# A change to a kernel

A Trainium2 kernel in Tile. Each change is traced through the code before it is run; then its result is given, and at the end why.

## The inputs

From the reference program:

~~~python
D_MODEL = 1024
BATCH = 1
SEQ = 512
DEPTH = 2
CHUNK = 64
EPS = 1e-6
A_HEADS = 4
A_WIDTH = D_MODEL
A_HEAD_DIM = A_WIDTH // A_HEADS
CONV_WIDTH = 4
B_HEADS = 8
B_WIDTH = D_MODEL
B_HEAD_DIM = B_WIDTH // B_HEADS
SB_BLOCK = 128
POOL_WINDOWS = (2, 4, 8, 16)
C_GROUPS = len(POOL_WINDOWS)
C_WIDTH = 2 * D_MODEL
C_GROUP_DIM = C_WIDTH // C_GROUPS
N_EVEN = (DEPTH + 1) // 2
N_ODD = DEPTH // 2
EVEN_SPLITS = [A_WIDTH] * 5 + [A_HEADS] * 2 + [B_WIDTH] * 4
EVEN_IN = sum(EVEN_SPLITS)
EVEN_OUT = A_WIDTH + B_WIDTH
ODD_IN = 2 * C_WIDTH
kernel_name = "hybrid_mlstm_stickbreak_pool_trunk"
_drawn_inputs = setup_inputs
def setup_inputs(seed: int = 0) -> dict:
    key = jax.random.key(seed)
    ks = jax.random.split(key, 14)
    f32 = jnp.float32
    x = jax.random.normal(ks[0], (BATCH, SEQ, D_MODEL), f32)
    pre_norm_g = 1.0 + 0.02 * jax.random.normal(ks[1], (DEPTH, D_MODEL), f32)
    post_norm_g = 1.0 + 0.02 * jax.random.normal(ks[2], (DEPTH, D_MODEL), f32)
    w_in_ab = jax.random.normal(ks[3], (N_EVEN, D_MODEL, EVEN_IN), f32) * D_MODEL ** -0.5
    conv_qk = jax.random.normal(ks[4], (N_EVEN, CONV_WIDTH, 2 * A_WIDTH), f32) * CONV_WIDTH ** -0.5
    bias_i = 0.1 * jax.random.normal(ks[5], (N_EVEN, A_HEADS), f32)
    bias_f = 3.0 + 3.0 * jax.random.uniform(ks[6], (N_EVEN, A_HEADS), f32)
    head_norm_g = 1.0 + 0.02 * jax.random.normal(ks[7], (N_EVEN, A_WIDTH), f32)
    w_out_ab = jax.random.normal(ks[8], (N_EVEN, EVEN_OUT, D_MODEL), f32) * EVEN_OUT ** -0.5
    w_in_c = jax.random.normal(ks[9], (N_ODD, D_MODEL, ODD_IN), f32) * D_MODEL ** -0.5
    pool_w = jax.random.normal(ks[10], (N_ODD, C_GROUPS, C_GROUP_DIM, C_GROUP_DIM), f32) * C_GROUP_DIM ** -0.5
    pool_scale = 1.0 + 0.1 * jax.random.normal(ks[11], (N_ODD, C_WIDTH), f32)
    w_out_c = jax.random.normal(ks[12], (N_ODD, C_WIDTH, D_MODEL), f32) * C_WIDTH ** -0.5
    return {"x": x, "pre_norm_g": pre_norm_g, "post_norm_g": post_norm_g,
            "w_in_ab": w_in_ab, "conv_qk": conv_qk, "bias_i": bias_i, "bias_f": bias_f,
            "head_norm_g": head_norm_g, "w_out_ab": w_out_ab,
            "w_in_c": w_in_c, "pool_w": pool_w, "pool_scale": pool_scale, "w_out_c": w_out_c}
def setup_inputs(seed=0):
    import zlib
    import numpy as np
    out = dict(_drawn_inputs(seed))
    spreads = {}
    factors = {'post_norm_g': 2.75, 'bias_i': 8.0, 'head_norm_g': 4.288}
    for name, (base, spread) in spreads.items():
        noise = np.random.default_rng([zlib.crc32(name.encode()), seed]).standard_normal(out[name].shape)
        drawn = base * np.exp(spread * noise) if base else spread * noise
        out[name] = __import__('jax').numpy.asarray(drawn.astype(out[name].dtype))
    for name, factor in factors.items():
        out[name] = (out[name] * factor).astype(out[name].dtype)
    return out
~~~

## The kernel

This version passes the check below.

~~~python
from contextlib import ExitStack
import concourse.bass as bass
import concourse.tile as tile
from concourse import mybir
from concourse.masks import make_identity
F32 = mybir.dt.float32
F32R = mybir.dt.float32r
AF = mybir.ActivationFunctionType
ALU = mybir.AluOpType
PSUM = bass.MemoryType.PSUM
DRAM = bass.MemoryType.DRAM
NOSYNC = mybir.DependencyInfo(mybir.DependencyClass.NoSync, mybir.DependencyReason.DATA)
P = 128
S = 512
D = 1024
NB = S // P
NWARM = 12
WIDE = 4 * 264
EVEN = tuple(range(8, 16)) + tuple(range(8))
EVEN2 = EVEN[12:] + EVEN[:12]
ODD = tuple(range(16))
ODD2 = ODD[12:] + ODD[:12]
EPS = 1e-6
HA, HB = 4, 8
WINDOWS = (2, 4, 8, 16)
QA, KA, VA, OA, ZA, GI = 0, 1024, 2048, 3072, 4096, 5120
QB, KB, VB, ZB = 5128, 6152, 7176, 8200
ROW = (0, 512, 896, 1152)
EN = 1280
TABLE = {AF.Silu: "silu_and_others", AF.Sigmoid: "sigmoid_and_others",
         AF.Exp: "natural_log_exp_and_others", AF.Ln: "natural_log_exp_and_others",
         AF.Sqrt: "sqrt_and_others"}
def body(nc, tc, x, pre_g, post_g, w_in, conv, b_i, b_f, hn_g, w_out, w_in_c, pool_w,
         pool_scale, w_out_c, out):
    V, A, G, T = nc.vector, nc.scalar, nc.gpsimd, nc.tensor
    base = tc.tile_pool(name="base", bufs=1)
    psum = tc.tile_pool(name="psum", bufs=1, space=PSUM)
    dram = tc.tile_pool(name="dram", bufs=1, space=DRAM)
    with base as base, psum as psum, dram as dram:
        def bank(tag, bufs, name):
            return psum.tile([P, 512], F32, tag=tag, bufs=bufs, name=name)
        def pj(name): return bank("pj", 2, name)
        def sc(name): return bank("sc", 2, name)
        def ac(name): return bank("ac", 2, name)
        def xa(name): return bank("xa", 1, name)
        def xb(name): return bank("xb", 1, name)
        table = {"ins": None, "set": None}
        def link(i):
            if table["ins"] is not None:
                tc.add_manual_dep(i.ins, table["ins"].name, NOSYNC, reason="table order")
            table["ins"] = i.ins
        def act(dst, src, func, **kw):
            if table["set"] != TABLE[func]:
                table["set"] = TABLE[func]
                link(A.preload_act_table_set(TABLE[func]))
            link(A.activation(dst, src, func, **kw))
        low = {}
        def behind(i, name):
            tc.add_manual_dep(i.ins, low[name].ins.name, NOSYNC, reason="order of splits")
        def split(src, hi, lo):
            A.activation(hi, src, AF.Copy)
            return V.tensor_tensor(lo, src, hi.bitcast(F32), op=ALU.subtract)
        def whl(name):
            return (base.tile([P, WIDE], F32R, tag="wh", bufs=4, name=f"wh_{name}"),
                    base.tile([P, WIDE], F32R, tag="wl", bufs=4, name=f"wl_{name}"))
        def load(parts, a, n, name):
            w32 = base.tile([P, 8 * WIDE // 4], F32, tag="w32", bufs=2, name=f"w32_{name}")
            w = w32[:, :a * n].rearrange("p (a n) -> p a n", a=a)
            for eng, dst, src in parts(w):
                eng.dma_start(dst, src.rearrange("(a p) n -> p a n", p=P))
            return w
        def halves(w, name, into=None):
            a, n = w.shape[1], w.shape[2]
            wh, wl = (t[:, :a * n].rearrange("p (a n) -> p a n", a=a) for t in (into or whl(name)))
            low[name] = split(w, wh, wl)
            return wh, wl
        def mm3(dst, lhs, rhs, first, last, **kw):
            (ah, al), (bh, bl) = lhs, rhs
            T.matmul(dst, lhsT=ah, rhs=bh, start=first, stop=False, **kw)
            T.matmul(dst, lhsT=ah, rhs=bl, start=False, stop=False, **kw)
            T.matmul(dst, lhsT=al, rhs=bh, start=False, stop=last, **kw)
        hTh = base.tile([P, 8, S], F32R, name="hTh")
        hTl = base.tile([P, 8, S], F32R, name="hTl")
        cT = base.tile([P, NB, HA], F32, name="cT")
        xr = x[0].rearrange("(a p) d -> p a d", p=P)
        ydr = dram.tile([P, 16, S], F32, name="ydr")
        scope, opening = ExitStack(), ExitStack()
        at = scope.enter_context(tc.tile_pool(name="att", bufs=1))
        first = opening.enter_context(tc.tile_pool(name="first", bufs=1))
        xt0 = [first.tile([P, D], F32, name=f"xt0{i}") for i in range(4)]
        xs0 = [first.tile([P, D], F32, name=f"xs0{i}") for i in range(2)]
        gain0 = first.tile([P, D], F32, name="gain0")
        for n in range(2):
            nc.sync.dma_start(xt0[0][:, n * 512:n * 512 + 512], xr[:, 0, n * 512:n * 512 + 512])
        nc.sync.dma_start(gain0, pre_g[0].partition_broadcast(P))
        ident = base.tile([P, P], F32, name="ident")
        make_identity(nc, ident)
        warm = xa("warm")
        for i in range(NWARM):
            T.matmul(warm[:, :P], lhsT=ident, rhs=ident, start=True, stop=True)
        ones, neg, tri, mean256 = (base.tile([P, P], F32R, name=n)
                                   for n in ("ones", "neg", "tri", "mean256"))
        one = base.tile([P, P], F32, name="one")
        G.memset(one, 1.0)
        G.tensor_copy(ones, one)
        G.tensor_scalar(neg, one, -1.0, None, op0=ALU.mult)
        G.tensor_scalar(mean256, one, 1.0 / 256.0, None, op0=ALU.mult)
        G.affine_select(one, one, pattern=[[-1, P]], base=0, channel_multiplier=1,
                        compare_op=ALU.is_ge, fill=0.0)
        G.tensor_scalar(tri, one, -1.0, None, op0=ALU.mult)
        eps = base.tile([P, 1], F32, name="eps")
        G.memset(eps, EPS)
        invc = base.tile([P, 16], F32, name="invc")
        for t in range(16):
            G.memset(invc[:, t:t + 1], 1.0 / (t + 1))
        vrow = base.tile([88, P], F32, name="vrow")
        gb = base.tile([4, 2], F32, name="gb")
        vecs = base.tile([P, 88], F32, name="vecs")
        def vectors():
            A.dma_start(vrow[0:64], conv[0].rearrange("k (c p) -> (k c) p", p=P))
            A.dma_start(vrow[64:72], hn_g[0].rearrange("(c p) -> c p", p=P))
            A.dma_start(vrow[72:88], pool_scale[0].rearrange("(c p) -> c p", p=P))
            A.dma_start(gb[:, 0:1], b_i.rearrange("a b -> b a"))
            A.dma_start(gb[:, 1:2], b_f.rearrange("a b -> b a"))
            vps = xa("vps")
            T.transpose(vps[:, :88], vrow, ident[:88, :88])
            V.tensor_copy(vecs, vps[:, :88])
        def cw(k, c): return vecs[:, k * 16 + c:k * 16 + c + 1]
        def hg(c): return vecs[:, 64 + c:65 + c]
        def psc(c): return vecs[:, 72 + c:73 + c]
        def rstd(ss, name):
            q, o = (base.tile([P, 1], F32, tag="rs", bufs=6, name=f"{n}_{name}") for n in "qo")
            act(q, ss, AF.Sqrt, scale=1.0 / D, bias=eps)
            V.reciprocal(o, q)
            return o
        def prenorm(xt, xs, tt, gain, name, parts=1, keep=None):
            ss = base.tile([P, 1], F32, tag="ss", bufs=4, name=f"ss_{name}")
            if parts == 1:
                A.activation(xs, xt, AF.Square, accum_out=ss)
            else:
                s2 = base.tile([P, 2], F32, name=f"s2_{name}")
                for n in range(2):
                    cs = slice(n * 512, n * 512 + 512)
                    A.activation(xs[:, cs], xt[:, cs], AF.Square, accum_out=s2[:, n:n + 1])
                V.tensor_tensor(ss, s2[:, 0:1], s2[:, 1:2], op=ALU.add)
            r = rstd(ss, name)
            for half in range(2):
                hs = slice(half * 512, half * 512 + 512)
                V.scalar_tensor_tensor(xs[:, hs], xt[:, hs], r, gain[:, hs], op0=ALU.mult,
                                       op1=ALU.mult)
                tp = sc(f"tp{half}_{name}")
                for j in range(4):
                    k = half * 4 + j
                    T.transpose(tp[:, j * P:(j + 1) * P], xs[:, k * P:(k + 1) * P], ident)
                dst = (slice(None), slice(half * 4, half * 4 + 4), slice(tt * P, tt * P + P))
                tp = tp.rearrange("p (a n) -> p a n", a=4)
                split(tp, hTh[dst], hTl[dst])
                if keep is not None:
                    A.activation(keep(half), tp, AF.Copy)
        def col_load(src, name):
            w = load(lambda t: [(nc.sync, t, src)], 8, 256, name)
            return [lambda i=i: halves(w[:, :, i * P:i * P + P], f"{name}_{i}") for i in range(2)]
        def col_proj(w, ps, n0=0, n1=S):
            for k in range(8):
                mm3(ps[:, n0:n1], (w[0][:, k], w[1][:, k]),
                    (hTh[:, k, n0:n1], hTl[:, k, n0:n1]), k == 0, k == 7)
        def project2(src, name):
            for i, w in enumerate(col_load(src, name)):
                ps = pj(f"ps_{name}_{i}")
                col_proj(w(), ps)
                yield ps
        def hblock(k, n):
            ix = (slice(None), slice(4 * k, 4 * k + 4), slice(256 * n, 256 * n + 256))
            return hTh[ix], hTl[ix]
        def ws(pool, name): return pool.tile([P, 8, P], F32, tag="ws", bufs=3, name=name)
        def four(t): return t.rearrange("p (a n) -> p a n", a=4)
        def activation_sums(pool, quarter, tile, order=()):
            hs = {"11": hblock(0, 0), "21": hblock(1, 0), "22": hblock(1, 1)}
            b11, b21, b12, b22 = quarter(0, 0), quarter(1, 0), quarter(0, 1), quarter(1, 1)
            made = {}
            for n in ("d3", "d1", "n2", "t4"):
                raw = four(ws(pool, f"raw_{n}").rearrange("p a n -> p (a n)"))
                x, y = {"d3": (b22, b12), "d1": (b11, b12), "n2": (made.get("d3"), b11),
                        "t4": (made.get("n2"), b21)}[n]
                for (cs, p), (_, q) in zip(x, y):
                    if n in ("d3", "d1"):
                        i = V.tensor_tensor(raw[:, :, cs], p, q, op=ALU.subtract)
                    else:
                        i = V.scalar_tensor_tensor(raw[:, :, cs], p, -1.0, q, op0=ALU.mult,
                                                   op1=ALU.subtract)
                    if order:
                        behind(i, order[len(made)])
                made[n] = [(cs, raw[:, :, cs]) for cs, _ in b11]
                hs[n] = [four(tile(f"{n}{e}")) for e in "hl"]
                split(raw, *hs[n])
            return hs
        def strassen2(pool, hs, src, name, dsts, silu=False):
            w = load(lambda t: [(nc.sync, t, src)], 8, 256, name)
            a11, a12, a21, a22 = (w[:, 4 * k:4 * k + 4, m * P:m * P + P]
                                  for m in range(2) for k in range(2))
            sums = [ws(pool, f"ws{i}_{name}") for i in range(2)]
            s1, s2, s3, s4 = sums[0][:, 4:], sums[0][:, :4], sums[1][:, :4], sums[1][:, 4:]
            first = halves(w[:, :, :P], f"{name}_a")
            V.tensor_tensor(s1, a21, a22, op=ALU.add)
            V.tensor_tensor(s2, s1, a11, op=ALU.add)
            second = halves(sums[0], f"{name}_b")
            V.tensor_tensor(s3, a11, a21, op=ALU.add)
            V.tensor_tensor(s4, a12, s2, op=ALU.add)
            third = halves(sums[1], f"{name}_c")
            fourth = halves(a22, f"{name}_d")
            def product(ps, wt, k0, b, start, stop):
                (wh, wl), (bh, bl) = wt, hs[b]
                for k in range(4):
                    mm3(ps, (wh[:, k0 + k], wl[:, k0 + k]), (bh[:, k], bl[:, k]),
                        start and k == 0, stop and k == 3, skip_group_check=True)
            def part(i): return pool.tile([P, 256], F32, tag="part", bufs=3, name=f"pt{i}_{name}")
            pa, pb, pe = (f(f"ps{n}_{name}")[:, :256] for f, n in ((pj, "a"), (xa, "b"), (xb, "e")))
            t1, t2, t5 = part(1), part(2), part(5)
            product(pa, first, 0, "11", True, True)
            A.activation(t1, pa, AF.Copy)
            product(pb, first, 4, "21", True, True)
            V.tensor_tensor(dsts[0][:, :256], pb, t1, op=ALU.add)
            product(pa, second, 0, "n2", False, True)
            A.activation(t2, pa, AF.Copy)
            product(pe, second, 4, "d1", True, True)
            A.activation(t5, pe, AF.Copy)
            product(pa, third, 0, "d3", False, True)
            V.scalar_tensor_tensor(dsts[1][:, 256:], pa, -1.0, t5, op0=ALU.mult, op1=ALU.subtract)
            product(pe, third, 4, "22", False, True)
            V.tensor_tensor(dsts[0][:, 256:], pe, t2, op=ALU.add)
            product(pa, fourth, 0, "t4", False, True)
            if silu:
                act(dsts[0], dsts[0], AF.Silu)
                act(dsts[1][:, 256:], dsts[1][:, 256:], AF.Silu)
                act(dsts[1][:, :256], pa, AF.Silu, scale=-1.0)
            else:
                A.activation(dsts[1][:, :256], pa, AF.Copy, scale=-1.0)
        def qkt(name): return at.tile([P, S], F32R, tag="qk", bufs=11, name=name)
        def tmp(name): return at.tile([P, S], F32, tag="tmp", bufs=7, name=name)
        def phi(name): return at.tile([P, S], F32R, tag="phi", bufs=4, name=name)
        def plo(name): return at.tile([P, S], F32R, tag="plo", bufs=4, name=name)
        def ozt(name): return at.tile([P, S], F32, tag="oz", bufs=7, name=name)
        def vtile(name):
            return (at.tile([P, NB, 256], F32R, tag="vh", bufs=2, name=f"vh_{name}"),
                    at.tile([P, NB, 256], F32R, tag="vl", bufs=2, name=f"vl_{name}"))
        v01 = [vtile(f"vb{h}") for h in range(2)]
        w01, h32 = [], []
        def values01(tt):
            ps = pj(f"psv01_{tt}")
            ts = slice(tt * P, tt * P + P)
            for k in range(8):
                wh, wl = w01[k // 2]
                mm3(ps, (hTh[:, k, ts], hTl[:, k, ts]), (wh[:, k % 2], wl[:, k % 2]),
                    k == 0, k == 7)
            for h in range(2):
                low["v01"] = split(ps[:, 256 * h:256 * h + 256], v01[h][0][:, tt], v01[h][1][:, tt])
        for tt in range(NB):
            h32.append([(tmp, ozt)[i](f"h32_{tt}{i}").rearrange("p (a n) -> p a n", a=4)
                        for i in range(2)])
            prenorm(xt0[tt], xs0[tt % 2], tt, gain0, f"p0{tt}", 1 if tt else 2, h32[tt].__getitem__)
            if tt == 0:
                for i in range(2):
                    if i:
                        nc.sync.dma_start(xt0[1], xr[:, 1])
                    w = load(lambda t: [(nc.sync, t[:, 2 * j:2 * j + 2],
                                         w_in[0, 512 * i + 256 * j:512 * i + 256 * j + 256,
                                              VB:VB + 512]) for j in range(2)], 4, 512, f"v01{i}")
                    w01.extend(halves(w[:, 2 * j:2 * j + 2], f"v01{i}{j}") for j in range(2))
                for t in range(2, NB):
                    nc.sync.dma_start(xt0[t], xr[:, t])
            else:
                values01(tt - 1)
        vectors()
        values01(NB - 1)
        gates = at.tile([P, NB, 8], F32, name="gates")
        rdr = dram.tile([4, EN + S], F32, name="rdr")
        def gate_rows():
            def blk(t): return t.rearrange("p (a n) -> p a n", a=NB)
            f0, ig, b = (ozt(f"gr{i}")[0:4] for i in range(3))
            gr = at.tile([P, EN + S], F32, tag="bc", bufs=1, name="gr")
            rows, en = gr[0:4, :EN], gr[0:4, EN:]
            t1 = gr[0:4, :S]
            ips, fps = sc("ips"), sc("fps")
            for tt in range(NB):
                T.transpose(ips[0:4, tt * P:tt * P + P], gates[:, tt, 0:4], ident)
                T.transpose(fps[0:4, tt * P:tt * P + P], gates[:, tt, 4:8], ident)
            V.tensor_scalar(ig, ips[0:4], gb[:, 0:1], None, op0=ALU.add)
            V.tensor_scalar(f0, fps[0:4], gb[:, 1:2], None, op0=ALU.add)
            A.activation(t1, f0, AF.Abs)
            act(t1, t1, AF.Exp, scale=-1.0)
            act(t1, t1, AF.Ln, bias=1.0)
            V.scalar_tensor_tensor(f0, f0, 0.0, t1, op0=ALU.min, op1=ALU.subtract)
            unit = ones[0:4].bitcast(F32)
            for B in range(NB):
                cs = slice(B * P, B * P + P)
                V.tensor_tensor_scan(b[:, cs], unit, f0[:, cs], 0.0, ALU.mult, ALU.add)
            g, last = f0, [b[:, B * P + P - 1:B * P + P] for B in range(NB)]
            V.tensor_tensor(g, ig, b, op=ALU.subtract)
            cr = blk(ig)
            for B in range(NB):
                V.tensor_scalar(cr[:, B], blk(g)[:, B], last[B], None, op0=ALU.add)
            cps = sc("cps")
            for B in range(NB):
                T.transpose(cps[:, 4 * B:4 * B + 4], cr[:, B], ident[:4, :4])
            V.tensor_copy(cT, cps[:, :16].rearrange("p (a n) -> p a n", a=NB))
            mx = ig
            for B in range(NB):
                cs = slice(B * P, B * P + P)
                V.tensor_tensor_scan(mx[:, cs], g[:, cs], g[:, cs], -1e30, ALU.max, ALU.max)
            m, d, bb = blk(g), blk(ig), blk(b)
            for B in range(NB):
                V.scalar_tensor_tensor(m[:, B], blk(mx)[:, B], 0.0 if B == 0 else m[:, B - 1, 127:128],
                                       bb[:, B], op0=ALU.max, op1=ALU.add)
            V.tensor_tensor(d, bb, m, op=ALU.subtract)
            tot = base.tile([4, 1], F32, name="tot")
            V.tensor_tensor(tot, last[1], last[2], op=ALU.add)
            for s in range(NB):
                for B in range(s, NB):
                    o = rows[:, ROW[s] + (B - s) * P:ROW[s] + (B - s + 1) * P]
                    if B == s:
                        V.tensor_scalar(o, d[:, B], last[B], None, op0=ALU.subtract)
                    elif B == s + 1:
                        V.tensor_copy(o, d[:, B])
                    else:
                        V.tensor_scalar(o, d[:, B], tot if B == s + 3 else last[s + 1], None, op0=ALU.add)
            nc.sync.dma_start(rdr[:, :EN], rows)
            def floor():
                act(en, g, AF.Exp, scale=-1.0)
                nc.sync.dma_start(rdr[:, EN:], en)
            return floor
        def conv_silu(ps, c, name):
            acc, u = ozt(f"cv_{name}"), ozt(f"u_{name}")
            A.activation(u, ps, AF.Copy)
            A.activation(acc, ps, AF.Copy, scale=cw(3, c))
            for j in range(1, 4):
                V.scalar_tensor_tensor(acc[:, j:], u[:, :S - j], cw(3 - j, c), acc[:, j:],
                                       op0=ALU.mult, op1=ALU.add)
            act(acc, acc, AF.Silu)
            h, l = qkt(f"h_{name}"), qkt(f"l_{name}")
            V.tensor_copy(h, acc)
            V.tensor_tensor(l, acc, h.bitcast(F32), op=ALU.subtract)
            return h, l
        def values(col, name, with_gates=False):
            vh, vl = vtile(name)
            n = 264 if with_gates else 256
            def parts(t):
                yield nc.sync, t[:, :, :256], w_in[0, :, col:col + 256]
                if with_gates:
                    yield A, t[:, :, 256:], w_in[0, :, GI:GI + 8]
            w8 = load(parts, 8, n, name)
            w = [halves(w8[:, 4 * j:4 * j + 4], f"{name}{j}") for j in range(2)]
            for tt in range(NB):
                ps = pj(f"psv_{name}{tt}")
                for k in range(8):
                    wh, wl = w[k // 4]
                    ts = slice(tt * P, tt * P + P)
                    mm3(ps[:, :n], (hTh[:, k, ts], hTl[:, k, ts]),
                        (wh[:, k % 4], wl[:, k % 4]), k == 0, k == 7)
                split(ps[:, :256], vh[:, tt], vl[:, tt])
                if with_gates:
                    V.tensor_copy(gates[:, tt], ps[:, 256:n])
            return vh, vl
        def raw2(col, name):
            out = []
            for i, ps in enumerate(project2(w_in[0, :, col:col + 256], name)):
                out.append(ozt(f"r_{name}_{i}"))
                A.activation(out[-1], ps, AF.Copy)
            return out
        def mlstm(h, q, k, v, bc):
            num = [ac(f"num{h}{j}") for j in range(2)]
            den = xa(f"den{h}")
            for si in range(NB):
                t0 = P * si
                n0 = min(t0, 256)
                s = sc(f"s{h}{si}")
                for j in range(2):
                    mm3(s[:, n0:], tuple(a[:, t0:t0 + P] for a in k[j]),
                        tuple(a[:, n0:] for a in q[j]), j == 0, j == 1)
                w = tmp(f"w{h}{si}")
                act(w[:, t0:], bc[:, ROW[si]:ROW[si] + S - t0], AF.Exp,
                    bias=cT[:, si, h:h + 1])
                V.scalar_tensor_tensor(w[:, t0:], s[:, t0:], 1.0 / 16.0, w[:, t0:],
                                       op0=ALU.mult, op1=ALU.mult)
                ph, pl = phi(f"ph{h}{si}"), plo(f"pl{h}{si}")
                if n0 < t0:
                    G.memset(ph[:, n0:t0].bitcast(F32), 0.0)
                    G.memset(pl[:, n0:t0].bitcast(F32), 0.0)
                split(w[:, t0:], ph[:, t0:], pl[:, t0:])
                first, last = si == 0, si == NB - 1
                for j in range(2):
                    mm3(num[j][:, n0:], tuple(a[:, si, j * P:j * P + P] for a in v),
                        (ph[:, n0:], pl[:, n0:]), first, last)
                if si == 0:
                    total = w
                else:
                    G.tensor_tensor(total[:, t0:], total[:, t0:], w[:, t0:], op=ALU.add)
            ph, pl = phi(f"dh{h}"), plo(f"dl{h}")
            split(total, ph, pl)
            T.matmul(den, lhsT=ones, rhs=ph, start=True, stop=False)
            T.matmul(den, lhsT=ones, rhs=pl, start=False, stop=True)
            return num, den
        def mlstm_den(h, den, bc):
            dd = tmp(f"dd{h}")
            A.activation(dd, den, AF.Abs)
            V.tensor_tensor(dd, dd, bc[:, EN:], op=ALU.max)
            A.activation(dd, dd, AF.Square, scale=EPS ** 0.5)
            return dd
        def mlstm_out(h, num, dd, o, z):
            mn = xb(f"mn{h}")
            for j in range(2):
                act(o[j], o[j], AF.Sigmoid)
            us, squares = [], []
            for j in range(2):
                us.append(tmp(f"u{h}{j}"))
                squares.append(tmp(f"u2{h}{j}"))
                V.tensor_tensor(us[j], num[j], o[j], op=ALU.mult)
                A.activation(squares[j], us[j], AF.Square)
            V.tensor_tensor(squares[0], squares[0], squares[1], op=ALU.add)
            ph, pl = phi(f"uh{h}"), plo(f"ul{h}")
            split(squares[0], ph, pl)
            T.matmul(mn, lhsT=mean256, rhs=ph, start=True, stop=False)
            T.matmul(mn, lhsT=mean256, rhs=pl, start=False, stop=True)
            V.tensor_tensor(dd, mn, dd, op=ALU.add)
            act(dd, dd, AF.Sqrt)
            V.reciprocal(dd, dd)
            for j in range(2):
                c = 2 * h + j
                act(z[j], z[j], AF.Silu)
                V.scalar_tensor_tensor(us[j], us[j], hg(c), dd, op0=ALU.mult, op1=ALU.mult)
                V.tensor_tensor(z[j], us[j], z[j], op=ALU.mult)
                G.dma_start(ydr[:, c], z[j])
        KW = dict(skip_group_check=True)
        class Stick:
            def __init__(self, h, q, k, v, vc, o):
                self.h, self.q, self.k, self.v, self.vc, self.o = h, q, k, v, vc, o
                self.sp, self.zp = {}, {}
            def scores(self, si, tag):
                t0 = P * si
                n0 = min(t0, 256)
                self.zp[si] = zp = tag(f"z{self.h}{si}")
                mm3(zp[:, n0:], tuple(a[:, t0:t0 + P] for a in self.k),
                    tuple(a[:, n0:] for a in self.q), True, True)
                self.sp[si] = a = tmp(f"a{self.h}{si}")
                A.activation(a[:, t0:], zp[:, t0:], AF.Abs)
            def soft_exp(self, si):
                a = self.sp[si][:, P * si:]
                act(a, a, AF.Exp, scale=-1.0)
            def soft_ln(self, si):
                t0 = P * si
                a = self.sp[si]
                act(a[:, t0:], a[:, t0:], AF.Ln, bias=1.0)
                V.scalar_tensor_tensor(a[:, t0:], self.zp[si][:, t0:], 0.0, a[:, t0:],
                                       op0=ALU.max, op1=ALU.add)
                G.affine_select(a[:, t0:t0 + P], a[:, t0:t0 + P], pattern=[[1, P]], base=-1,
                                channel_multiplier=-1, compare_op=ALU.is_ge, fill=0.0)
            def sums(self, si):
                h, t0 = self.h, P * si
                p0 = t0 + P
                zp, sp = self.zp[si], self.sp[si]
                prev = self.sp.get(si + 1)
                if si == NB - 1:
                    T.matmul(zp[:, t0:], lhsT=tri[:, :].bitcast(F32), rhs=sp[:, t0:],
                             start=False, stop=True, **KW)
                    return
                if si == NB - 2:
                    T.matmul(zp[:, p0:], lhsT=neg[:, :].bitcast(F32), rhs=prev[:, p0:],
                             start=False, stop=False, **KW)
                else:
                    rh, rl = phi(f"rh{h}{si}"), plo(f"rl{h}{si}")
                    split(prev[:, p0:], rh[:, p0:], rl[:, p0:])
                    T.matmul(zp[:, p0:], lhsT=neg, rhs=rh[:, p0:], start=False, stop=False, **KW)
                    T.matmul(zp[:, p0:], lhsT=neg, rhs=rl[:, p0:], start=False, stop=False, **KW)
                sh, sl = phi(f"sh{h}{si}"), plo(f"sl{h}{si}")
                split(sp[:, t0:], sh[:, t0:], sl[:, t0:])
                T.matmul(zp[:, t0:], lhsT=tri, rhs=sh[:, t0:], start=False, stop=False, **KW)
                T.matmul(zp[:, t0:], lhsT=tri, rhs=sl[:, t0:], start=False, stop=True, **KW)
                if si:
                    V.tensor_tensor(sp[:, p0:], sp[:, p0:], prev[:, p0:], op=ALU.add)
            def weigh(self, si):
                h, t0 = self.h, P * si
                n0 = min(t0, 256)
                own = self.zp[si][:, t0:t0 + P]
                V.tensor_scalar(own, own, 0.0, None, op0=ALU.min)
                w = tmp(f"A{h}{si}")
                act(w[:, t0:], self.zp[si][:, t0:], AF.Exp)
                G.affine_select(w[:, t0:t0 + P], w[:, t0:t0 + P], pattern=[[1, P]], base=-1,
                                channel_multiplier=-1, compare_op=ALU.is_ge, fill=0.0)
                ph, pl = phi(f"Ah{h}{si}"), plo(f"Al{h}{si}")
                if n0 < t0:
                    G.memset(ph[:, n0:t0].bitcast(F32), 0.0)
                    G.memset(pl[:, n0:t0].bitcast(F32), 0.0)
                split(w[:, t0:], ph[:, t0:], pl[:, t0:])
                mm3(self.o[:, n0:], tuple(t[:, si, self.vc:self.vc + P] for t in self.v),
                    (ph[:, n0:], pl[:, n0:]), si == NB - 1, si == 0, **KW)
            def close(self, z):
                V.tensor_tensor(z, self.o, z, op=ALU.mult)
                G.dma_start(ydr[:, 8 + self.h], z)
        def stick_pair(pair, tags):
            def first(si, t):
                for s, tag in zip(pair, t):
                    s.scores(si, tag)
                for s in pair:
                    s.soft_exp(si)
                for s in pair:
                    s.soft_ln(si)
            def second(si):
                for s in pair:
                    s.sums(si)
                for s in pair:
                    s.weigh(si)
            for si in range(NB - 1, -1, -1):
                first(si, tags[si % 2])
                if si < NB - 1:
                    second(si + 1)
            second(0)
        def heads_b(u):
            q, k = [], []
            for j, ps in enumerate(project2(w_in[0, :, QB + 256 * u:QB + 256 * u + 256], f"qb{u}")):
                q.append((qkt(f"qbh{u}{j}"), qkt(f"qbl{u}{j}")))
                A.activation(q[j][0], ps, AF.Copy, scale=P ** -0.5)
                V.scalar_tensor_tensor(q[j][1], ps, P ** -0.5, q[j][0].bitcast(F32),
                                       op0=ALU.mult, op1=ALU.subtract)
            for j, ps in enumerate(project2(w_in[0, :, KB + 256 * u:KB + 256 * u + 256], f"kb{u}")):
                k.append((qkt(f"kbh{u}{j}"), qkt(f"kbl{u}{j}")))
                split(ps, *k[j])
            v = v01[u] if u < 2 else values(VB + 256 * u, f"vb{u}", u == 2)
            return [Stick(2 * u + j, q[j], k[j], v, j * P, ac(f"o{2 * u + j}"))
                    for j in range(2)]
        def out_tile(steps, ps, a):
            ends = steps[-1][2]
            for group in ([(s, (n,)) for n in range(2) for s in steps] if ends else
                          [(s, (0, 1)) for s in steps]):
                ((wh, wl), (yh, yl), last, first), ns = group
                ta = slice(a * P, a * P + P)
                for l, r in ((yh, wh), (yh, wl), (yl, wh)):
                    for n in ns:
                        T.matmul(ps[a][n], lhsT=l[:, ta], rhs=r[:, 0, n * 512:n * 512 + 512],
                                 start=(first and l is yh and r is wh), stop=(last and l is yl))
        def y_split(src, tiles):
            y = [t.rearrange("p (a n) -> p a n", a=2) for t in tiles]
            split(src, y[0], y[1])
            return [(y[0][:, i], y[1][:, i]) for i in range(2)]
        def y_back(tile):
            def src(half, c):
                t = tile(f"yt{half}{c}").rearrange("p (a n) -> p a n", a=2)
                nc.sync.dma_start(t, ydr[:, c:c + 2, half * 256:half * 256 + 256])
                return t
            return src
        def out_steps(wsrc, ysrc, half, ps, tiles, name, order, held=None, into=None, ready=None,
                      stag=None, after=None):
            kept, late, raw = {}, [], {}
            def fetch(i):
                if i < 16 and not (i == 0 and ready):
                    raw[i] = ysrc(half, order[i])
            fetch(0)
            for i, c in enumerate(order):
                if i % 2 == 0:
                    fetch(i + 2)
                    y = ready if i == 0 and ready else y_split(raw[i], tiles(f"{name}{half}{c}"))
                w = (held or {}).get(c)
                if w is None:
                    if i % 2 == 0:
                        w2 = load(lambda t: [(nc.sync, t, wsrc[c * P:c * P + 256])], 2, D,
                                  f"wo_{name}{half}{c}")
                    w = halves(w2[:, c % 2:c % 2 + 1], f"wo_{name}{half}{c}", (into or {}).get(c))
                if c in (into or {}) or i >= 12:
                    kept[c] = w
                step = (w, y[c % 2], i == 15, i == 0)
                if stag is None or i < stag:
                    for a in range(2):
                        out_tile([step], ps, a)
                else:
                    late.append(step)
            if late:
                for a in range(2):
                    out_tile(late, ps, a)
                    after(a)
            return kept
        for u in range(HB // 2):
            pair = heads_b(u)
            if u == 0:
                opening.close()
                sums = scope.enter_context(tc.tile_pool(name="sums", bufs=1))
                hs = activation_sums(at, lambda k, n: [(slice(P * i, P * i + P), h32[2 * n + i][k])
                                                       for i in range(2)],
                                     lambda n: sums.tile([P, D], F32R, name=n),
                                     ("v01", "kb0_0", "kb0_1", "kb0_1"))
            stick_pair(pair, ((sc, sc), (xa, xb)))
            z = raw2(ZB + 256 * u, f"zb{u}")
            if u == 2:
                den_floor = gate_rows()
            if u == 3:
                den_floor()
            for j in range(2):
                act(z[j], z[j], AF.Silu)
                pair[j].close(z[j])
        for h in range(HA):
            if h == 0:
                v = values(VA, "va0")
            q, k = ([conv_silu(ps, co + 2 * h + j, f"{off}_{2 * h + j}") for j, ps in
                     enumerate(project2(w_in[0, :, off + 256 * h:off + 256 * h + 256],
                                        f"qa{off}_{h}"))] for off, co in ((QA, 0), (KA, 8)))
            bc = at.tile([P, EN + S], F32, tag="bc", bufs=1, name=f"bc{h}")
            nc.sync.dma_start(bc, rdr[h].partition_broadcast(P))
            for s in range(NB):
                t = bc[:, ROW[s]:ROW[s] + P]
                G.affine_select(t, t, pattern=[[1, P]], base=0, channel_multiplier=-1,
                                compare_op=ALU.is_ge, fill=-1e30)
            if h:
                v = values(VA + 256 * h, f"va{h}")
            num, den = mlstm(h, q, k, v, bc)
            dd = mlstm_den(h, den, bc)
            o, z = ([ozt(f"r_{n}{h}_{j}") for j in range(2)] for n in ("oa", "za"))
            if h == HA - 1:
                ready = y_split(y_back(tmp)(0, EVEN[0]), (qkt("yh_early"), qkt("yl_early")))
            for t, off, n in ((o, OA, "oa"), (z, ZA, "za")):
                strassen2(at, hs, w_in[0, :, off + 256 * h:off + 256 * h + 256], f"{n}{h}", t)
            mlstm_out(h, num, dd, o, z)
        ps0 = [[sc("op00"), sc("op01")], [pj("op10"), pj("op11")]]
        held = out_steps(w_out[0], y_back(tmp), 0, ps0, lambda n: (qkt(f"yh_{n}"), qkt(f"yl_{n}")), "e", EVEN,
                         ready=ready)
        soon = base.tile([P, 8 * WIDE // 4], F32, tag="w32", bufs=2, name="soon")
        early = [y_back(lambda n, i=i: soon[:, i * S:i * S + S])(1, EVEN2[2 * i]) for i in range(2)]
        scope.close()
        def post(ps, sq, gain, res, dst, name, store=None):
            ss = base.tile([P, 2], F32, tag="ss2", bufs=2, name=f"ss2_{name}")
            for n in range(2):
                cs = slice(n * 512, n * 512 + 512)
                A.activation(sq[:, cs], ps[n], AF.Square, accum_out=ss[:, n:n + 1])
                V.tensor_tensor(dst[:, cs], ps[n], gain[:, cs], op=ALU.mult)
            s1 = base.tile([P, 1], F32, tag="ss", bufs=4, name=f"s1_{name}")
            V.tensor_tensor(s1, ss[:, 0:1], ss[:, 1:2], op=ALU.add)
            r = rstd(s1, f"po_{name}")
            for n in range(2):
                cs = slice(n * 512, n * 512 + 512)
                V.scalar_tensor_tensor(dst[:, cs], dst[:, cs], r, res[:, cs], op0=ALU.mult,
                                       op1=ALU.add)
                if store is not None:
                    nc.sync.dma_start(store[:, cs], dst[:, cs])
        with tc.tile_pool(name="odd", bufs=1) as od:
            def gains(g, name):
                t = big(name)
                nc.sync.dma_start(t, g.partition_broadcast(P))
                return t
            def big(name, dtype=F32): return od.tile([P, D], dtype, tag="big", bufs=8, name=name)
            def ytiles(n):
                return (od.tile([P, S], F32R, tag="phi", bufs=5, name=f"yh_{n}"),
                        od.tile([P, S], F32R, tag="plo", bufs=5, name=f"yl_{n}"))
            load_y = y_back(lambda n: od.tile([P, S], F32, tag="sz", bufs=4, name=n))
            def back(half, c): return early[1] if c == EVEN2[2] else load_y(half, c)
            ready = y_split(early[0], ytiles("first"))
            xn = od.tile([P, NB, D], F32, name="xn")
            y32 = od.tile([P, 16, S], F32, name="y32")
            gpo, gpr = gains(post_g[0], "g_post0"), gains(pre_g[1], "g_pre1")
            def finish_even(ps, tt):
                xt = big(f"xe{tt}")
                nc.sync.dma_start(xt, xr[:, tt])
                t = big(f"xse{tt}")
                post(ps, t, gpo, xt, xn[:, tt], f"e{tt}")
                n0 = tt % 2 * P
                prenorm(xn[:, tt], t, tt, gpr, f"p1{tt}", 1,
                        lambda i: y32[:, tt // 2 * 8 + 4 * i:tt // 2 * 8 + 4 * i + 4, n0:n0 + P])
            for a in range(2):
                finish_even(ps0[a], a)
            ps1 = [[xa("op20"), xb("op21")], [ac("op30"), ac("op31")]]
            out_steps(w_out[0], back, 1, ps1, ytiles, "e", EVEN2, held, None, ready, 14,
                      lambda a: finish_even(ps1[a], 2 + a))
            def quarter(k, n): return [(slice(0, 256), y32[:, 8 * n + 4 * k:8 * n + 4 * k + 4, 0:256])]
            for g, w in enumerate(WINDOWS):
                pooled = []
                cur4 = []
                for j in range(4):
                    c = 4 * g + j
                    cur = od.tile([P, 16 + S], F32, tag="win", bufs=6, name=f"p_{c}")
                    G.memset(cur[:, :16], 0.0)
                    cur4.append(cur)
                wsrc = [w_in_c[0, :, 512 * g + 256 * i:512 * g + 256 * i + 256] for i in range(2)]
                if g == 0:
                    wj = [t() for i in range(2) for t in col_load(wsrc[i], f"p{g}{i}")]
                    for j, n0 in ((j, n0) for n0 in (0, 256) for j in range(4)):
                        ps = pj(f"ps_p{4 * g + j}_{n0}")
                        col_proj(wj[j], ps, n0, n0 + 256)
                        A.activation(cur4[j][:, 16 + n0:16 + n0 + 256], ps[:, n0:n0 + 256], AF.Copy)
                else:
                    for i in range(2):
                        strassen2(od, hs, wsrc[i], f"p{g}{i}", [t[:, 16:] for t in cur4[2 * i:2 * i + 2]])
                for j in range(4):
                    c = 4 * g + j
                    cur = cur4[j]
                    p32 = cur[:, 16:]
                    sm = od.tile([P, 16 + S], F32, tag="win", bufs=6, name=f"s_{c}")[:, 16:]
                    if w == 2:
                        V.tensor_tensor(sm, p32, cur[:, 15:15 + S], op=ALU.add)
                    else:
                        V.tensor_tensor_scan(sm, p32, cur[:, 16 - w:16 + S - w], 0.0, ALU.add,
                                             ALU.subtract)
                    e = w - 1
                    G.tensor_tensor(sm[:, :e], sm[:, :e], invc[:, :e], op=ALU.mult)
                    G.tensor_tensor(sm[:, :e], sm[:, :e], p32[:, :e], op=ALU.subtract)
                    V.scalar_tensor_tensor(sm[:, e:], sm[:, e:], 1.0 / w, p32[:, e:], op0=ALU.mult,
                                           op1=ALU.subtract)
                    ph = od.tile([P, S], F32R, tag="phi", bufs=5, name=f"pph{c}")
                    pl = od.tile([P, S], F32R, tag="plo", bufs=5, name=f"ppl{c}")
                    split(sm, ph, pl)
                    pooled.append((ph, pl))
                sz = []
                for i in range(2):
                    zsrc = w_in_c[0, :, 2048 + 512 * g + 256 * i:2304 + 512 * g + 256 * i]
                    pair = [od.tile([P, S], F32, tag="sz", bufs=4, name=f"sz{4 * g + 2 * i + j}")
                            for j in range(2)]
                    if g == 0:
                        for j, ps in enumerate(project2(zsrc, f"z{g}{i}")):
                            act(pair[j], ps, AF.Silu)
                    else:
                        strassen2(od, hs, zsrc, f"z{g}{i}", pair, True)
                    sz.extend(pair)
                if g == 0:
                    hs = activation_sums(od, quarter, lambda n: big(n, F32R))
                w4 = load(lambda t: [(nc.sync, t, pool_w[0, g])], 4, 512, f"pw{g}")
                pw = [halves(w4[:, 2 * i:2 * i + 2], f"pw{g}{i}") for i in range(2)]
                for e in range(4):
                    c = 4 * g + e
                    ps = ac(f"mx{c}")
                    for k in range(4):
                        wh, wl = pw[k // 2]
                        mm3(ps, (wh[:, k % 2, e * P:e * P + P], wl[:, k % 2, e * P:e * P + P]),
                            pooled[k], k == 0, k == 3)
                    V.scalar_tensor_tensor(y32[:, c], ps, psc(c), sz[e], op0=ALU.mult, op1=ALU.mult)
            gpo1 = gains(post_g[1], "g_post1")
            def y_odd(half, c): return y32[:, c:c + 2, half * 256:half * 256 + 256]
            outr = out[0].rearrange("(a p) d -> p a d", p=P)
            def finish_odd(ps, tt):
                t, q = big(f"xo{tt}"), big(f"xq{tt}")
                post(ps, q, gpo1, xn[:, tt], t, f"o{tt}", outr[:, tt])
            ps0 = [[xa("oq00"), xb("oq01")], [sc("oq10"), sc("oq11")]]
            into = {c: tuple(t[:, 2 * i:2 * i + 2].rearrange("p a n -> p (a n)") for t in (hTh, hTl))
                    for i, c in enumerate(ODD[8:12])}
            held = out_steps(w_out_c[0], y_odd, 0, ps0, ytiles, "o", ODD, into=into)
            for a in range(2):
                finish_odd(ps0[a], a)
            ps1 = [[pj("oq20"), pj("oq21")], [ac("oq30"), ac("oq31")]]
            out_steps(w_out_c[0], y_odd, 1, ps1, ytiles, "o", ODD2, held, None, None, 12,
                      lambda a: finish_odd(ps1[a], 2 + a))
_INS = ["x", "pre_norm_g", "post_norm_g", "w_in_ab", "conv_qk", "bias_i", "bias_f",
        "head_norm_g", "w_out_ab", "w_in_c", "pool_w", "pool_scale", "w_out_c"]
_OUTS = [((1, 512, 1024), "float32")]
def kernel(**inputs):
    import numpy as _np
    import concourse.bacc as _bacc
    from concourse.bass_utils import run_bass_kernel_spmd as _run
    nc = _bacc.Bacc("TRN2", target_bir_lowering=False, num_devices=1,
                    dynamic_dma_scratch_size=1024)
    arrays, args = {}, []
    for n in _INS:
        a = _np.ascontiguousarray(inputs[n])
        arrays[f"in_{n}"] = a
        args.append(nc.dram_tensor(f"in_{n}", a.shape, mybir.dt.from_np(a.dtype),
                                   kind="ExternalInput").ap())
    for i, (s, d) in enumerate(_OUTS):
        args.append(nc.dram_tensor(f"out_{i}", s, mybir.dt.from_np(_np.dtype(d)),
                                   kind="ExternalOutput").ap())
    with tile.TileContext(nc, schedule_with_timeline_sim=True) as tc:
        body(nc, tc, *args)
    r = _run(nc, [arrays], core_ids=[0])
    return r.results[0]["out_0"]
~~~

## The check

Each version is built for the chip and then run in the instruction-level simulator with its race detector on. The run must end, and the outputs must be finite and agree with the reference within bounds. A version can fail by a data race, a semaphore race, a deadlock, NaN or inf, wrong values, a read of memory that it has not written, or a refusal by the build. The simulator fills memory that was never written with NaN and refuses most reads of bytes that still belong to an earlier tile. Tile gives a tile its slot at its first write; tiles of one tag take their slots in the order in which the code first writes them, while other ready work may be reordered; a deadlock over slots is found when the kernel is built.

## Change 1, to the kernel above

~~~diff
--- before.py
+++ after.py
@@ -39,11 +39,9 @@
     with base as base, psum as psum, dram as dram:
         def bank(tag, bufs, name):
             return psum.tile([P, 512], F32, tag=tag, bufs=bufs, name=name)
-        def pj(name): return bank("pj", 2, name)
-        def sc(name): return bank("sc", 2, name)
+        def pj(name): return bank("pj", 3, name)
+        def sc(name): return bank("sc", 3, name)
         def ac(name): return bank("ac", 2, name)
-        def xa(name): return bank("xa", 1, name)
-        def xb(name): return bank("xb", 1, name)
         table = {"ins": None, "set": None}
         def link(i):
             if table["ins"] is not None:
@@ -95,7 +93,7 @@
         nc.sync.dma_start(gain0, pre_g[0].partition_broadcast(P))
         ident = base.tile([P, P], F32, name="ident")
         make_identity(nc, ident)
-        warm = xa("warm")
+        warm = sc("warm")
         for i in range(NWARM):
             T.matmul(warm[:, :P], lhsT=ident, rhs=ident, start=True, stop=True)
         ones, neg, tri, mean256 = (base.tile([P, P], F32R, name=n)
@@ -122,7 +120,7 @@
             A.dma_start(vrow[72:88], pool_scale[0].rearrange("(c p) -> c p", p=P))
             A.dma_start(gb[:, 0:1], b_i.rearrange("a b -> b a"))
             A.dma_start(gb[:, 1:2], b_f.rearrange("a b -> b a"))
-            vps = xa("vps")
+            vps = sc("vps")
             T.transpose(vps[:, :88], vrow, ident[:88, :88])
             V.tensor_copy(vecs, vps[:, :88])
         def cw(k, c): return vecs[:, k * 16 + c:k * 16 + c + 1]
@@ -214,7 +212,7 @@
                     mm3(ps, (wh[:, k0 + k], wl[:, k0 + k]), (bh[:, k], bl[:, k]),
                         start and k == 0, stop and k == 3, skip_group_check=True)
             def part(i): return pool.tile([P, 256], F32, tag="part", bufs=3, name=f"pt{i}_{name}")
-            pa, pb, pe = (f(f"ps{n}_{name}")[:, :256] for f, n in ((pj, "a"), (xa, "b"), (xb, "e")))
+            pa, pb, pe = (f(f"ps{n}_{name}")[:, :256] for f, n in ((pj, "a"), (pj, "b"), (pj, "e")))
             t1, t2, t5 = part(1), part(2), part(5)
             product(pa, first, 0, "11", True, True)
             A.activation(t1, pa, AF.Copy)
@@ -368,7 +366,7 @@
             return out
         def mlstm(h, q, k, v, bc):
             num = [ac(f"num{h}{j}") for j in range(2)]
-            den = xa(f"den{h}")
+            den = sc(f"den{h}")
             for si in range(NB):
                 t0 = P * si
                 n0 = min(t0, 256)
@@ -406,7 +404,7 @@
             A.activation(dd, dd, AF.Square, scale=EPS ** 0.5)
             return dd
         def mlstm_out(h, num, dd, o, z):
-            mn = xb(f"mn{h}")
+            mn = sc(f"mn{h}")
             for j in range(2):
                 act(o[j], o[j], AF.Sigmoid)
             us, squares = [], []
@@ -585,8 +583,9 @@
                                                        for i in range(2)],
                                      lambda n: sums.tile([P, D], F32R, name=n),
                                      ("v01", "kb0_0", "kb0_1", "kb0_1"))
-            stick_pair(pair, ((sc, sc), (xa, xb)))
-            z = raw2(ZB + 256 * u, f"zb{u}")
+            stick_pair(pair, ((sc, sc), (sc, sc)))
+            z = [ozt(f"r_zb{u}_{j}") for j in range(2)]
+            strassen2(at, hs, w_in[0, :, ZB + 256 * u:ZB + 256 * u + 256], f"zb{u}", z)
             if u == 2:
                 den_floor = gate_rows()
             if u == 3:
@@ -662,7 +661,7 @@
                         lambda i: y32[:, tt // 2 * 8 + 4 * i:tt // 2 * 8 + 4 * i + 4, n0:n0 + P])
             for a in range(2):
                 finish_even(ps0[a], a)
-            ps1 = [[xa("op20"), xb("op21")], [ac("op30"), ac("op31")]]
+            ps1 = [[sc("op20"), pj("op21")], [ac("op30"), ac("op31")]]
             out_steps(w_out[0], back, 1, ps1, ytiles, "e", EVEN2, held, None, ready, 14,
                       lambda a: finish_even(ps1[a], 2 + a))
             def quarter(k, n): return [(slice(0, 256), y32[:, 8 * n + 4 * k:8 * n + 4 * k + 4, 0:256])]
@@ -732,7 +731,7 @@
             def finish_odd(ps, tt):
                 t, q = big(f"xo{tt}"), big(f"xq{tt}")
                 post(ps, q, gpo1, xn[:, tt], t, f"o{tt}", outr[:, tt])
-            ps0 = [[xa("oq00"), xb("oq01")], [sc("oq10"), sc("oq11")]]
+            ps0 = [[sc("oq00"), sc("oq01")], [sc("oq10"), pj("oq11")]]
             into = {c: tuple(t[:, 2 * i:2 * i + 2].rearrange("p a n -> p (a n)") for t in (hTh, hTl))
                     for i, c in enumerate(ODD[8:12])}
             held = out_steps(w_out_c[0], y_odd, 0, ps0, ytiles, "o", ODD, into=into)
~~~

### Trace

1. Hunks in order.
- `pj` and `sc` go from 2 to 3 slots; `xa`, `xb` are removed; `ac` stays at 2.
- `warm` moves from `xa` to `sc`.
- `vps` moves from `xa` to `sc`.
- `strassen2`: `pa`, `pb`, `pe` all come from `pj`.
- `mlstm`: `den` moves to `sc`.
- `mlstm_out`: `mn` moves to `sc`.
- `stick_pair` gets tags `((sc, sc), (sc, sc))`; `z` for head pair `u` comes from two `ozt` tiles filled by `strassen2(at, hs, ...)` instead of `raw2`.
- Even layer `ps1` becomes `[[sc, pj], [ac, ac]]`.
- Odd layer `ps0` becomes `[[sc, sc], [sc, pj]]`.

2. PSUM space. Each tile is `[P, 512]` fp32, 2 KiB per partition. The Trainium skill, "PSUM — Partial Sum Buffer", gives 8 banks of 2 KiB per partition. The sum is 3 + 3 + 2 = 8 banks; before it was 2 + 2 + 2 + 1 + 1 = 8. It fits. No use of `xa` or `xb` remains: `warm`, `vps`, `pb`, `pe`, `den`, `mn`, the stick tags and both `ps` lists were all of them.

3. `warm` and `vps`. `warm` is written by 12 matmuls and never read, so its slot frees after the last. `vps` is written by one transpose and read by `V.tensor_copy(vecs, vps[:, :88])`. The `tp` tiles of `prenorm` each free after `split` and `keep`, which need no later `sc` tile. Nothing waits in a circle here.

4. `stick_pair` code order. The loop is `for si in range(NB - 1, -1, -1): first(si, tags[si % 2])`, then `if si < NB - 1: second(si + 1)`. For `u = 0`, heads 0 and 1:
- si = 3: `first(3)` writes `z03`, `z13`.
- si = 2: `first(2)` writes `z02`, `z12`; then `second(3)`.
- si = 1: `first(1)` writes `z01`, `z11`; then `second(2)`.
- si = 0: `first(0)` writes `z00`, `z10`; then `second(1)`; last `second(0)`.
`z03` is last touched in `weigh(3)`: `act(w[:, t0:], self.zp[si][:, t0:], AF.Exp)`. In code order four score tiles are live before `second(3)`. The old tags gave four slots (two `sc`, `xa`, `xb`); now there are three.

5. Slots. `z03`, `z13`, `z02` take the three `sc` slots. `z12` needs a fourth and must wait until one of the three is released. Can `second(3)` for head 0 be moved ahead of the `z12` matmuls? By data alone it could: `sums(3)` reads `sp[3]` and writes `zp[3]`, and `weigh(3)` reads `zp[3]`. None of it reads `z12`. So the question is whether a manual edge or a tag order ties `weigh(3)` behind `z12`.

6. Manual edges. Every `act` call ends with `link(A.activation(dst, src, func, **kw))`, and `link` does `tc.add_manual_dep(i.ins, table["ins"].name, NOSYNC, reason="table order")`. All `act` instructions therefore form one chain in code order. From `first(2)` on the chain is:
- `soft_exp(2)` head 0, on `a02`;
- `soft_exp(2)` head 1, on `a12`;
- `soft_ln(2)` head 0, then head 1;
- `weigh(3)` Exp head 0, reading `z03`;
- `weigh(3)` Exp head 1, reading `z13`.
The Exp of `weigh(3)` head 0 is thus ordered after `soft_exp(2)` head 1.

7. What `soft_exp(2)` head 1 needs. It reads `a12`, written in `scores` by `A.activation(a[:, t0:], zp[:, t0:], AF.Abs)`, which reads `z12`. `z12` is written by `mm3(zp[:, n0:], ...)`, which needs an `sc` slot.

8. Can any of the three holders be released?
- `z03`: needs the Exp of `weigh(3)` head 0, chained behind `soft_exp(2)` head 1.
- `z13`: needs the Exp of `weigh(3)` head 1, later still in the chain.
- `z02`: needs the Exp of `weigh(2)` head 0, after `first(1)` in the chain.
Each release depends on `z12` having been written, and `z12` waits for a release. The cycle is closed. Tiles of one tag are first written in code order, so `z12` cannot jump ahead of `z02`; had it done so, `soft_exp(2)` head 0 would block on `z02` the same way, since the chain needs both si = 2 tiles written before either si = 3 tile is freed: four slots against three.

9. The tag order gives the same result without the chain. `weigh(3)` writes `w = tmp(f"A{h}{si}")`, tag `tmp`. The `tmp` tile `a12` comes earlier in code, so it is first written before `A03`. Its first write is the Abs that reads `z12`. The Exp that writes `A03` is the last reader of `z03`. This second path closes the same cycle, on every schedule, at `u = 0`, and a deadlock over slots is found at build time.

10. `strassen2` with three `pj` tiles. First writes run `pa`, `pb`, `pe`, three tiles in three slots, each in its own bank. The preceding `pj` tiles (`ps_kb*`, `psv_*`) free after their splits. `product(pa, second, 0, "n2", False, True)` adds onto bits set by the earlier `start=True` group, and no other group starts in that bank while `pa` lives. In order.

11. New `z` for the B heads. `hs` is bound at `u == 0` before `stick_pair`, so it exists at the first call. `src` is 1024 × 256, matching `load(..., 8, 256, name)`. All four quarters are written: `dsts[0][:, :256]`, `dsts[1][:, 256:]`, `dsts[0][:, 256:]`, `dsts[1][:, :256]`; with `silu=False` the values are raw, and the later `act(z[j], z[j], AF.Silu)` applies once. Tags `ws` and `part` already exist in `at`, so SBUF does not grow. The `h32` tiles in `ozt` are consumed by `activation_sums`, leaving room among 7 slots.

12. `den` and `mn`. `den` is first written after the `si` loop, by `T.matmul(den, lhsT=ones, rhs=ph, start=True, stop=False)`, when the `s` tiles have been read by the `scalar_tensor_tensor`. It frees at the Abs in `mlstm_den`. `mn` then finds a free slot.

13. Even output. `op00`, `op01` hold two `sc` slots, `op10`, `op11` two `pj` slots. `finish_even(ps0[0], 0)` needs `tp` tiles from `sc`: one slot is free and `post` frees two more. `op20` holds one `sc`, `op21` one `pj`, leaving two `sc` slots for `tp`. Sufficient.

14. Odd output. `oq00`, `oq01`, `oq10` fill `sc`; `post` takes no PSUM tile. `oq11` plus `oq20`, `oq21` make three `pj`; `oq30`, `oq31` two `ac`. All eight banks are used, none oversubscribed.

15. Weighing. Space, `strassen2`, `den`, `mn` and both output stages close. The one fault found is the slot cycle in `stick_pair`: `z12` waits for an `sc` slot, and all three holders are freed only by Exp instructions ordered after a read of `z12`, both by the `link` chain and by the `tmp` tag order. It does not depend on timing. The forecast is a deadlock reported while the kernel is built, before any simulation.

Verdict before the run: it deadlocks (chance of passing: 3 in 100).

### Result

The version deadlocked.

~~~text
DeadlockException: Deadlock detected!
Tile z12_594 (needed by I-595, InstMatmult from kernel.py::77) is waiting for a slot of tag 'sc' of pool 'psum' (bufs=3); all of that tag's slots are held by z02_588, z03_567, z13_573.
Tile qbl11_1003 (needed by I-1005, InstTensorScalarPtr from kernel.py::519) is waiting for a slot of tag 'qk' of pool 'att' (bufs=11); all of that tag's slots are held by kbh00_496, kbh01_529, kbl00_497, kbl01_530, qbh00_428, qbh01_461, qbh10_969, qbh11_1002, qbl00_429, qbl01_462, qbl10_970.
Tile psa_zb1_1343 (needed by I-1349, InstMatmult from kernel.py::77) is waiting for a slot of tag 'pj' of pool 'psum' (bufs=3); all of that tag's slots are held by ps_kb1_0_1008, ps_kb1_1_1041, ps_qb1_1_973.
Tile wh_qb2_0_1450 (needed by I-1452, InstActivation from kernel.py::59) is waiting for a slot of tag 'wh' of pool 'base' (bufs=4); all of that tag's slots are held by wh_zb1_a_1323, wh_zb1_b_1329, wh_zb1_c_1335, wh_zb1_d_1339.
Tile w32_vb2_1585 (needed by I-1587, InstDMACopy from kernel.py::68) is waiting for a slot of tag 'w32' of pool 'base' (bufs=2); all of that tag's slots are held by w32_kb2_1515, w32_qb2_1447.
If the tiles on a line above must be live at the same time, raise bufs= for their tag or give some of them another tag.
  line 761, in kernel: with tile.TileContext(nc, schedule_with_timeline_sim=True) as tc:
~~~

## Trying a fix

Steps 4 to 9 found this: z12_594 waits for tag sc while z02_588, z03_567 and z13_573 hold its three slots. The tag argument of stick_pair must supply a fourth bank; pj can lend one, since ac carries both output sums. The other message lines are work queued behind it.

~~~diff
--- before.py
+++ after.py
@@ -584,5 +584,5 @@
                                      lambda n: sums.tile([P, D], F32R, name=n),
                                      ("v01", "kb0_0", "kb0_1", "kb0_1"))
-            stick_pair(pair, ((sc, sc), (sc, sc)))
+            stick_pair(pair, ((sc, sc), (sc, pj)))
             z = [ozt(f"r_zb{u}_{j}") for j in range(2)]
             strassen2(at, hs, w_in[0, :, ZB + 256 * u:ZB + 256 * u + 256], f"zb{u}", z)
~~~

Live scores become at most three in sc and one in pj: z03, z02 and z12 against z13. second(3) then frees z03 and z13 before z01 and z11. The kb projections release pj before z13, and pa, pb and pe follow z11 in tag order. Space stays at eight banks. The remaining risk is accuracy or a hidden slot fault in the new Strassen z, which the build had not reached the end of. Chance of passing: 88 in 100.

The patched version passed the check.

The check passed, though the patched version was not run on a chip. The patch cures the fault and keeps the three-slot tags and the Strassen `z`. The price is that `z13` and `z11` are now `pj` tiles, so a product tile of the `strassen2` after the pair may have to wait for `z11` to be released. The try counted at most one score tile in `pj`, and had `second(3)` free `z13` before `z11`. That is not ensured. `z01` must wait for `z03`, since `sc` is full, but `z11` can take another of the three `pj` slots while `z13` is still held. Two `pj` slots may therefore hold scores at once, and this closes no cycle, since the release of `z13` does not depend on `z11`. Another place to mend is the loop in `stick_pair`, with `second(si + 1)` before `first(si, ...)`, at the cost of the stagger; that was not run. No hunk was tested alone.

## Why change 1 failed

The rule comes from the loop's code, its ordering edges and the check's slot rule. `first(si, ...)` precedes `second(si + 1)` in the code. That alone would let `second(3)` be moved ahead of `z12`, but the `link` chain and the order of first writes in tag `tmp` hold the Exp of `weigh(3)` behind reads of both si = 2 tiles. So two blocks of two heads must be written before any score tile is freed, which takes four slots. Before the change, odd si used `xa` and `xb` and even si the two `sc` slots, so the same loop and the same `link` chain had four banks.

On a chip. The build stops while the instructions are being ordered, so no program exists and nothing reaches a chip.

The trace in hindsight. The forecast was right. Steps 5 to 8 decided it, with the waiting tile, its three holders and the cycle through the `link` chain; step 9 gave a second path through tag `tmp`, and the message does not say which edge binds. The failing build was never simulated. The patched version keeps the hunks of steps 10 to 14 (three `pj` tiles in `strassen2`, the new `z`, `den`, `mn`, both output stages), and its pass bears out that they hold together under the check, with the second head's scores at odd si now placed in `pj`. The trace named no second fault, and none showed.

To carry over. When PSUM tags are merged or their `bufs` changed under a staggered loop, count the tiles first written before the earliest one's last reader, and check whether a manual ordering chain or another tag's write order holds that reader behind the tile that waits for a slot.
